# A change to a kernel

A Trainium2 kernel in raw Bass. Each change is traced through the code before it is run; then its result is given, and at the end why.

## The inputs

From the reference program:

~~~python
D_MODEL = 1024
BATCH = 1
SEQ = 512
DEPTH = 2
DEC_BATCH = 8
DEC_SEQ = 1
PAST_LEN = 4096
PAGE_SIZE = 128
MLA_HEADS = 8
Q_RANK = 384
KV_RANK = 256
NOPE_DIM = 64
ROPE_DIM = 32
V_DIM = 64
MLA_WIDTH = MLA_HEADS * V_DIM
ROPE_THETA = 10000.0
Q_BLOCK = 128
GMLP_GROUPS = 8
GMLP_CHUNK = 128
GMLP_WIDTH = 512
GMLP_GDIM = GMLP_WIDTH // GMLP_GROUPS
GLA_HEADS = 4
GLA_DK = 64
GLA_DV = 128
GLA_KW = GLA_HEADS * GLA_DK
GLA_VW = GLA_HEADS * GLA_DV
GLA_GATE_RANK = 16
GLA_TAU = 16.0
GLA_CHUNK = 64
N_BRANCH = 3
D_FF = ((8 * D_MODEL // 3 + 255) // 256) * 256
IN_SPLITS = (Q_RANK, KV_RANK, ROPE_DIM, GMLP_WIDTH, GMLP_WIDTH, GLA_KW, GLA_KW, GLA_VW,
             GLA_GATE_RANK, GLA_VW, N_BRANCH * D_MODEL)
D_IN = sum(IN_SPLITS)
kernel_name = 'hybrid_mla_gmlp_gla_decoder_step'
~~~

The reference program's inputs, by name, type and shape:

~~~text
x_prompt: float32 [1, 512, 1024]
x_sample: float32 [8, 1, 1024]
cache_ckv: float32 [2, 320, 128, 256]
cache_krope: float32 [2, 320, 128, 32]
state_gla: float32 [2, 8, 4, 64, 128]
page_table: int32 [8, 32]
g_mix: float32 [2, 1024]
w_in: float32 [2, 1024, 6320]
g_q: float32 [2, 384]
w_uq: float32 [2, 384, 8, 96]
g_kv: float32 [2, 256]
w_uk: float32 [2, 256, 8, 64]
w_uv: float32 [2, 256, 8, 64]
g_v: float32 [2, 512]
b_v: float32 [2, 512]
w_s: float32 [2, 8, 128, 128]
b_s: float32 [2, 8, 128]
w_a2: float32 [2, 16, 256]
b_a: float32 [2, 256]
g_gla: float32 [2, 128]
w_pa: float32 [2, 512, 1024]
w_pb: float32 [2, 512, 1024]
w_pc: float32 [2, 512, 1024]
w_o: float32 [2, 1024, 1024]
g_ffn: float32 [2, 1024]
w_gu: float32 [2, 1024, 5632]
w_down: float32 [2, 2816, 1024]
g_final: float32 [1024]
~~~

## The kernel

This version passes the check below. Parts that the changes do not touch are left out, as marked.

~~~python
import numpy as np
from contextlib import ExitStack
import concourse.bass as bass
from concourse import mybir
F32, F32R, BF16, I32 = mybir.dt.float32, mybir.dt.float32r, mybir.dt.bfloat16, mybir.dt.int32
ALU, ACT, AX = mybir.AluOpType, mybir.ActivationFunctionType, mybir.AxisListType
D, TP, TS, DEPTH, DEC = 1024, 512, 8, 2, 8
T, HT = TP + TS, (TP + TS) // 2
KD = D // 128
PAGE, NPG = 128, 32
H, QR, KVR, NOPE, ROPE = 8, 384, 256, 64, 32
GW, GH, GV = 512, 4, 128
# ... lines 13 to 16 left out
SC = float((NOPE + ROPE) ** -0.5)
NEG = -1e30
LEVELS = [16, 8, 4, 2, 1, 32, 64]
POFF = {3: 0, 0: 512, 2: 640, 1: 1024}
TOFF = {0: 0, 1: 512, 3: 896, 2: 1024}
G_MIX, G_Q, G_KV, G_V, B_V, B_A, G_GLA, G_FFN, G_FIN = 0, 8, 11, 13, 17, 21, 23, 24, 32
RAW_RING, W_RING, AHEAD = 5, 3, 2
K_SLOTS, V_SLOTS = 3, 6
KCOL = 2 * PAGE + PAGE * ROPE // 128
KEY_FILLERS = ("ga", "gg00", "gg01", "gq0", "gk0", "gv00", "gv01", "gq1", "gk1", "gv10", "gv11", "gg10", "gg11")
KEYS_FIRST = 2
# ... lines 28 to 33 stand in the diff
    inv = np.power(np.float32(10000.0), -np.arange(16, dtype=np.float32) * np.float32(2.0) / np.float32(32.0)).astype(np.float32)
    ang = (pos[None, :] * inv[:, None]).astype(np.float32)
    cos, sin = np.cos(ang), np.sin(ang)
    cos2, sin2 = np.concatenate([cos, cos]), np.concatenate([-sin, sin])
    one = np.ones((64, T), np.float32)
    rot = np.concatenate([one, cos2, sin2, cos2, sin2, one, cos2, cos2, cos2, cos2, sin2, sin2, sin2, sin2])
    rot = rot.reshape(4, 128, T).transpose(1, 0, 2).reshape(128, 4 * T)
    i = np.arange(128)
    ident = np.eye(128)
    neg = np.where(i[None, :] <= i[:, None], 0.0, NEG)
    tri = (i[:, None] <= i[None, :]).astype(np.float32)
# ... lines 45 to 71 left out
def host_slab(name, v, l):
# ... lines 73 to 79 left out
    if name == "uv":
        return rows(v["w_uv"], 0, 2, block(0, 512))
# ... lines 82 to 120 left out
def laid_out(v):
    v = {n: (x.reshape(DEPTH, x.shape[1], -1) if n in ("w_uq", "w_uk", "w_uv") else x) for n, x in v.items()}
    out = constants()
    out["gains"] = gain_columns(v)
    out["spatial"] = spatial_rows(v)
# ... lines 126 to 129 left out
    pages = v["cache_ckv"].shape[1]
    latent = v["cache_ckv"].reshape(DEPTH, pages, PAGE, 2, 128).transpose(0, 1, 4, 3, 2).reshape(DEPTH, pages, 128, 2 * PAGE)
    roped = v["cache_krope"].reshape(DEPTH, pages, 4, PAGE // 4, ROPE).transpose(0, 1, 2, 4, 3).reshape(DEPTH, pages, 128, PAGE // 4)
# ... lines 133 to 140 left out
    for n in ("state_gla", "w_uv"):
        out[n] = v[n]
    return out
class Signals:
# ... lines 145 to 155 left out
    def mark(self, key, event=None, by=1):
        sem = self.sem(key)
        self.count[key] += by
        self.last = (key, self.count[key])
        if event is not None:
            layer = -1 if event.split()[0] in ("raw", "whi", "wlo") else self.layer
            assert (layer, event) not in self.at, event
            self.at[layer, event] = self.last
        return sem, by
    def same(self, event, other):
        self.at[self.layer, event] = self.at[self.layer, other]
    def upto(self, event, layer=None):
        if not self.known:
            return self.sem("pages_loaded"), 16
        layer = self.layer if layer is None else layer
        key, value = self.known[layer, event] if (layer, event) in self.known else self.known[-1, event]
        return self.sem(key), value
# ... lines 173 to 175 left out
def plan():
# ... lines 177 to 215 left out
    for n, name in enumerate(KEY_FILLERS):
        lin(name)
        groups.extend(f"K{w // 4}" for w in range(KEY_START[n], KEY_START[n + 1]) if w % 4 == 0)
# ... lines 219 to 274 left out
def places(groups, narrow):
    at, before, held, turn = {}, {}, {}, 0
    first, used = {}, [-3, -3, -2, -2, -4, -4, -1, -1]
    for n, g in enumerate(groups):
        if prompt_banks(g):
            banks = prompt_banks(g)
        elif g[0] == "K" and g[1].isdigit():
# ... lines 282 to 303 left out
        before[g] = sorted({held[b] for b in banks if b in held}, key=groups.index)
# ... lines 305 to 321 left out
def trunk(nc, a, known):
    groups, slabs, narrow = plan()
    first_bank, before, ahead = places(groups, narrow)
# ... lines 325 to 327 left out
    with stack:
        S = Signals(nc, stack, known)
        mark, upto, own = S.mark, S.upto, S.own
        cursor = [(nc.sbuf_base + 31) // 32 * 32]
        top = [0]
        def sb(name, shape, dt=F32):
            size = int(np.prod(shape[1:])) * mybir.dt.size(dt)
            t = nc.alloc_sbuf_tensor_at(name, shape, dt, offset=cursor[0])
            cursor[0] += (size + 31) // 32 * 32
            top[0] = max(top[0], cursor[0])
            return t
# ... lines 339 to 343 left out
        cursor[0] = raw_at
# ... lines 345 to 354 left out
        lev = sb("lev", [128, 6, 32])
        gn = sb("gn", [128, 40])
        one1 = sb("one1", [128, 1])
        ptab = sb("ptab", [1, DEC * NPG], I32)
        tri, newm = sb("tri", [128, 128]), sb("newm", [128, 10])
        fixed = cursor[0]
        vf, uf = xT[:, 0:4, :], xT[:, 4:8, :]
        brh, brl = {}, {}
        cursor[0] = x_at
        brh[1], brl[1] = sb("hbh", [128, 4, T], F32R), sb("hbl", [128, 4, T], F32R)
        cursor[0] = x_at
# ... lines 366 to 371 stand in the diff
        after_acc = cursor[0]
        cursor[0] = mix_at
        ckvf, krot = sb("ckvf", [128, 2, T]), sb("krot", [128, T])
        cqf = sb("cqf", [128, 3, T])
        cursor[0] -= 6240
        P0 = sb("P0", [128, 1280])
        cursor[0] += 6240 - 5120
        rot = sb("rot", [128, 2, T])
        assert cursor[0] <= after_acc
        cursor[0] = after_acc
        smp, qsf = sb("smp", [8, 288]), sb("qsf", [128, H, TS])
# ... lines 383 to 395 left out
        qxh = [sb(f"qxh{e}", [128, T], F32R) for e in range(2)]
        qxl = [sb(f"qxl{e}", [128, T], F32R) for e in range(2)]
        after_heads = cursor[0]
        vh, vl = sb("vh", [128, 4, 512], F32R), sb("vl", [128, 4, 512], F32R)
        PTh = sb("PTh", [128, 1280], F32R)
        PTl = sb("PTl", [128, 1280], F32R)
        mx = [sb(f"mx{i}", [128, 4]) for i in range(2)]
        nmx = [sb(f"nmx{i}", [128, 4]) for i in range(2)]
        rsum = [sb(f"rsum{i}", [128, 4]) for i in range(2)]
        rrec = [sb(f"rrec{i}", [128, 4]) for i in range(2)]
        P = [P0, P1]
# ... lines 407 to 412 stand in the diff
        cursor[0] = tail_at
        wsT = sb("wsT", [128, 8, 128])
        bsb, w00 = sb("bsb", [128, 4, 128]), sb("w00", [128, 4])
        cursor[0] = tail_at
        gsig = [sb(f"gsig{i}", [128, T]) for i in range(2)]
        gtmp = sb("gtmp", [128, T])
        sn8, kn = sb("sn8", [128, DEC]), sb("kn", [128, 3, DEC])
        cursor[0] = sample_at
        wuvf = sb("wuvf", [128, 2, 512])
        Oacc, OT = sb("Oacc", [128, KVR]), sb("OT", [128, 2, 128])
        assert cursor[0] <= queries_at
        cursor[0] = queries_at
        qlz = sb("qlz", [128, 6, DEC, 32])
        ring_at = cursor[0]
        kpg = [sb(f"kpg{i}", [128, 4, 2, KCOL]) for i in range(K_SLOTS)]
        after_ring = cursor[0]
        assert ring_at + 4 * 8 * KCOL <= after_queries and cursor[0] <= after_heads
        cursor[0] = ring_at
        vpg = [sb(f"vpg{i}", [128, 4, KVR]) for i in range(V_SLOTS)]
# ... lines 432 to 434 left out
        cursor[0] = after_ring
        scs = sb("scs", [128, NPG * PAGE])
# ... lines 437 to 446 left out
        cursor[0] = fixed
# ... lines 448 to 450 left out
        assert cursor[0] <= mix_at
        cursor[0] = after_acc
        brh[2], brl[2] = sb("hch", [128, 4, T], F32R), sb("hcl", [128, 4, T], F32R)
        after_c = cursor[0]
        cursor[0] = sq_at
        ztok, stok = sb("ztok", [128, 4, 256]), sb("stok", [128, 4, 256])
        assert cursor[0] <= var_at
        cursor[0] = sq_at
        kvs = sb("kvs", [8, 3, 128])
        cursor[0] = var_at
        bts = [sb(f"bt{p}", [128, TP]) for p in range(2)]
        assert cursor[0] <= var_at + 4160
        cursor[0] = queries_at
        S0, S1 = sb("S0", [128, DEC, 128]), sb("S1", [128, DEC, 128])
        assert cursor[0] <= after_c
        cursor[0] = after_c
# ... lines 467 to 474 left out
        cursor[0] = after_ring
# ... lines 476 to 481 left out
        cursor[0] = ring_at + 4 * 1024 * V_SLOTS
        assert after_c + 5 * 4096 <= cursor[0]
        Salls = [sb("Sall0", [128, 5, 128])]
        cursor[0] = after_ring
        Salls.append(sb("Sall1", [128, 5, 128]))
        cursor[0] = mix_at
        mh = sb("mh", [128, KD, T], F32R)
        cursor[0] = after_c
        ml = sb("ml", [128, KD, T], F32R)
        cursor[0] = fixed
# ... lines 492 to 500 left out
        def halves(ap):
            return ap.rearrange("p (a b) -> p a b", a=2)
        def rows(w, l, k0, nk, c0, m):
            return w[bass.ds(l, 1), k0 * 128:(k0 + nk) * 128, c0:c0 + m].rearrange("a (k p) m -> p (a k) m", p=128)
        slab_at = np.concatenate([[0], np.cumsum([slab_columns(n) for n, _ in slabs])]).tolist()
        def slab(name, hi):
            nk = nk_of(name)
            i, n = S.layer * NS + si[name], slab_columns(name)
            return (wh[i % W_RING][:, 0:n] if hi else wl[i % RAW_RING][:, 0:n]).rearrange("p (k m) -> p k m", k=nk)
        def wait_slab_used(eng, who, i):
            l, i = i // NS, i % NS
# ... lines 512 to 517 stand in the diff
            n = slab_columns(slabs[i][0])
            act.dma_start(raw[g % RAW_RING][:, 0:n], a["wpack"][bass.ds(l, 1), :, slab_at[i]:slab_at[i] + n].rearrange("a p m -> p (a m)")).then_inc(*mark(f"raw_loaded{g % RAW_RING}", f"raw {g}", 16))
            S.last = last
        pool_pages = a["cache_keys"].shape[1]
        def page_numbers(engine, u):
            return nc.values_load_multi_w_load_instructions(
                ptab[0:1, 8 * u:8 * u + 8], engines=[engine], min_val=0, max_val=pool_pages - 1,
                skip_runtime_bounds_check_because="the table was clamped to the pool on the chip")[1]
        block = stack.enter_context(nc.Block())
        @block.vector
        def _(dve):
# ... lines 529 to 561 left out
            def normed(n, src, gain, dh, dl, prefix, place=None):
                pend = []
                for k in range(n):
# ... lines 565 to 571 left out
                    if len(pend) == 2:
                        kk, yy = pend.pop(0)
                        lo(f"{prefix}{kk}", [(dl[:, kk, :], yy, dh[:, kk, :])])
                for kk, yy in pend:
                    lo(f"{prefix}{kk}", [(dl[:, kk, :], yy, dh[:, kk, :])])
# ... lines 577 to 587 left out
            dve.wait_ge(*upto("ld ident"))
            dve.wait_ge(*own())
            dve.tensor_copy(identb[:, :], ident[:, :]).then_inc(*mark("setup_step"))
            dve.wait_ge(*upto("ld gains", 0))
            prev = None
            for k in range(8):
                dve.wait_ge(*upto(f"x in {k}"))
                y = scaled_row(xT, k, G_MIX, "h", -1)
                if prev is not None:
# ... lines 597 to 602 left out
            dve.tensor_scalar(ptab[:, :], ptab[:, :], 0, pool_pages - 1, ALU.max, ALU.min).then_inc(*mark("setup_step", "pages clamped"))
            dve.wait_ge(*upto("ld neg"))
            dve.tensor_copy(negb[:, :], P0[:, 0:128]).then_inc(*mark("setup_step", "negb"))
            dve.wait_ge(*upto("ld new"))
            dve.wait_ge(*own())
            for l in range(DEPTH):
# ... lines 609 to 618 left out
                dve.wait_ge(*upto("ld rot"))
# ... lines 620 to 625 left out
                dve.tensor_tensor(halves(krot[:, :]), pair("krB"), halves(rotk[:, 1, :]), ALU.mult).then_inc(*mark("dve_evac", "free krB"))
# ... lines 627 to 629 left out
                dve.tensor_tensor(krot[:, :], krt[:, :], krot[:, :], ALU.add).then_inc(*mark("dve_step"))
                dve.wait_ge(*own())
                dve.tensor_tensor(krot[:, :], krot[:, :], rs[:, :], ALU.mult).then_inc(*mark("value_ready", "krot"))
                lo("krot", [(kxl[0][64:128, :], krot[64:128, 0:TP], kxh[0][64:128, :]),
                            (kxl[1][0:64, :], krot[0:64, 0:TP], kxh[1][0:64, :])])
# ... lines 635 to 645 left out
                dve.tensor_copy(kn[:, 0:2, :], ckvf[:, :, TP:T])
                dve.tensor_copy(kn[:, 2, :], krot[:, TP:T]).then_inc(*mark("dve_evac", "kn"))
# ... lines 648 to 658 left out
                def keys(j):
# ... lines 660 to 699 left out
                def latent_queries():
                    dve.wait_ge(*upto("pe q7"))
                    dve.wait_ge(*upto("pe k3"))
                    dve.memset(qlz[:, :, :, :], 0.0).then_inc(*mark("dve_step"))
                    dve.wait_ge(*own())
                    dve.wait_ge(*upto("pe ql"))
                    for e in range(2):
                        for kk in range(6):
                            r, of = (slice(0, 128), e) if kk < 2 else (slice(32 * (kk - 2), 32 * (kk - 2) + 32), 1 - e)
                            src = bank("ql", of)[r, 32 * min(kk, 2):32 * min(kk, 2) + 32].rearrange("p (m b) -> p b m", m=4)
                            for g in range(2):
                                ins = dve.tensor_copy(qlz[r, kk, 4 * g:4 * g + 4, 8 * g + e:8 * g + 8:2], src[:, 4 * g:4 * g + 4, :])
# ... lines 712 to 715 left out
                keys(0)
# ... lines 717 to 721 left out
                for h in range(8):
# ... lines 723 to 729 left out
                    if h % 2 == 0 and h < 6:
                        keys((h + 2) // 2)
# ... lines 732 to 742 left out
                dve.wait_ge(*upto("ld ws"))
# ... lines 744 to 752 left out
                def key_maximum(n):
                    dve.wait_ge(*upto(f"free K{n}"))
                    dve.tensor_reduce(mxs[:, n:n + 1], scs[:, 512 * n:512 * n + 512], AX.X, ALU.max).then_inc(*mark("dve_evac", f"max K{n}"))
                def spatial():
                    dve.wait_ge(*upto("u scaled"))
                    pend = []
                    for i in range(4):
                        y = ynext()
                        dve.wait_ge(*own())
                        dve.tensor_scalar(y[:, TP:T], vf[:, i, TP:T], w00[:, i:i + 1], bsb[:, i, 0:1], ALU.mult, ALU.add).then_inc(*mark("dve_step"))
                        dve.wait_ge(*own())
                        dve.wait_ge(*upto(f"pe mx{i}"))
                        dve.tensor_tensor(y[:, 0:TP].rearrange("p (c t) -> p c t", c=4),
                                          bank(f"mx{i}").rearrange("p (c t) -> p c t", c=4),
                                          bsb[:, i, :].unsqueeze(1).broadcast_to([128, 4, 128]), ALU.add).then_inc(*mark("dve_evac", f"free mx{i}"))
                        dve.wait_ge(*upto(f"free mx{i}"))
                        dve.tensor_tensor(y[:, :], y[:, :], uf[:, i, :], ALU.mult).then_inc(*mark("value_ready", f"y hb{i}"))
                        pend.append((i, y))
                        if len(pend) == 2 or i == 3:
                            for ii, yy in (pend if i == 3 else [pend.pop(0)]):
                                dve.wait_ge(*upto(f"y hb{ii}"))
# ... lines 774 to 779 stand in the diff
                        dve.memset(ga[:, :], 1.0).then_inc(*mark("dve_step"))
                        dve.wait_ge(*own())
                        dve.wait_ge(*upto("pe ga"))
                        dve.tensor_tensor(halves(ga[0:16, :]), pair("ga")[0:16], halves(rs[0:16, :]), ALU.mult).then_inc(*mark("dve_evac", "free ga"))
                    elif name[:2] == "gq":
                        dve.wait_ge(*upto("ha kept"))
                        dve.wait_ge(*upto(f"pe {name}"))
# ... lines 787 to 792 stand in the diff
                    if n == 3:
                        dve.wait_ge(*upto("act uf"))
                        for i in range(4):
                            ins = dve.tensor_tensor(uf[:, i, :], uf[:, i, :], rs[:, :], ALU.mult)
                        ins.then_inc(*mark("dve_step", "u scaled"))
                    if n == 2:
                        dve.wait_ge(*upto("out ckv"))
# ... lines 800 to 807 stand in the diff
                dve.tensor_reduce(nms[:, 0:1], mxs[:, :], AX.X, ALU.max).then_inc(*mark("dve_step"))
                dve.wait_ge(*own())
                dve.tensor_scalar(nms[:, 1:2], nms[:, 0:1], -SC, None, ALU.mult).then_inc(*mark("value_ready", "nms"))
                def gate(j, m):
                    dve.wait_ge(*upto(f"pe g{j}{m}"))
                    dve.wait_ge(*own())
                    if (j, m) == (1, 0):
                        dve.wait_ge(*upto("lo hb3"))
                    dve.tensor_tensor(halves(gsig[m % 2][:, :]), pair(f"g{j}{m}"), halves(rs[:, :]), ALU.mult).then_inc(*mark("gate_scaled", f"gate {j}{m}"))
                def merged(j, m):
                    dve.wait_ge(*upto(f"sig {j}{m}"))
# ... lines 819 to 863 left out
                for c in range(8):
                    if c:
                        gate(1, c)
                    if c < 7:
                        if c:
                            dve.wait_ge(*upto(f"read V{8 * c - 1}"))
# ... lines 870 to 906 left out
                def sample_output():
                    dve.wait_ge(*upto("pe oh"))
                    src = bank("oh")[:, 0:64].rearrange("p (m e b) -> p e m b", e=2, b=8)
                    for e in range(2):
                        r = slice(64 * e, 64 * e + 64)
                        ins = dve.tensor_copy(ysm[r, :, :], src[r, e, :, :])
                    ins.then_inc(*mark("dve_evac", "free oh"))
                    for k in range(2):
                        rows = brl[0][:, 2 * k:2 * k + 2, 0:TP]
                        lo(f"ha{k}", [(rows, rows.bitcast(F32), brh[0][:, 2 * k:2 * k + 2, 0:TP])])
# ... lines 917 to 1040 left out
                for m in range(8):
# ... lines 1042 to 1047 left out
                    if prev is not None:
# ... lines 1049 to 1060 left out
                for m in range(8):
# ... lines 1062 to 1066 left out
                    if prev is not None:
# ... lines 1068 to 1071 left out
                for f in range(KF):
# ... lines 1073 to 1080 left out
                    if prev is not None:
# ... lines 1082 to 1091 left out
                for m in range(8):
# ... lines 1093 to 1097 left out
                    if l + 1 < DEPTH:
                        if m == 0:
                            dve.wait_ge(*upto("ld gains", l + 1))
                        y = scaled_row(xT, m, G_MIX, "h", l)
                        if prev is not None:
                            lo(f"h{m - 1}", [(hl[:, m - 1, :], prev[:, :], hh[:, m - 1, :])])
                        prev = y
                if prev is not None:
# ... lines 1106 to 1120 left out
        def _(act):
# ... lines 1122 to 1174 left out
            for l in range(DEPTH):
# ... lines 1176 to 1191 left out
                hi("krot", [(kxh[0][64:128, :], krot[64:128, 0:TP]), (kxh[1][0:64, :], krot[0:64, 0:TP])], ["krot"])
# ... lines 1193 to 1225 left out
                def output(h):
                    r = slice(64 * (h % 2), 64 * (h % 2) + 64)
                    act.wait_ge(*upto(f"pe o{h}"))
                    act.activation(oa[r, h // 2, :], bank(f"o{h}")[r, :], ACT.Copy).then_inc(*mark("act_evac", f"free o{h}"))
# ... lines 1230 to 1234 left out
                act.wait_ge(*upto("x kept"))
# ... lines 1236 to 1267 left out
                def key_scores(n):
                    act.wait_ge(*upto(f"pe K{n}"))
                    act.activation(scs[:, 512 * n:512 * n + 512], bank(f"K{n}"), ACT.Copy).then_inc(*mark("act_evac", f"free K{n}"))
                def gate(j, m):
                    weights(si[f"g{j}{m}"])
                    act.wait_ge(*upto(f"gate {j}{m}"))
                    act.activation(gsig[m % 2][:, :], gsig[m % 2][:, :], ACT.Sigmoid).then_inc(*mark("act_step", f"sig {j}{m}"))
                def branch_c(name):
                    if name[:2] == "gg":
                        act.wait_ge(*upto(f"free {name}"))
                        dst = sgs[int(name[2])][:, int(name[3]), :]
# ... lines 1279 to 1292 stand in the diff
                    act.activation(scs[:, 512 * c:512 * c + 512], scs[:, 512 * c:512 * c + 512], ACT.Exp, bias=nms[:, 1:2], scale=SC,
                                   accum_out=lc[:, c:c + 1]).then_inc(*mark("act_evac", f"exps {c}"))
                    if c == 1:
                        weights(si["g10"])
                act.wait_ge(*upto("zmin"))
                act.activation(stok[:, :, :].rearrange("p (a c) d -> p a (c d)", a=2), pair("at", 512), ACT.Abs).then_inc(*mark("act_evac", "free at"))
                act.wait_ge(*upto("zmin s"))
                act.activation(zsm[:, 1, :], bank("as")[:, 0:16], ACT.Abs).then_inc(*mark("act_evac", "free as"))
                for tile, scale, func, bias in ((stok, -1.0, ACT.Exp, 0.0), (stok, 1.0, ACT.Ln, one1[:, :])):
                    act.wait_ge(*own())
                    act.activation(tile[:, :, :], tile[:, :, :], func, bias=bias, scale=scale)
# ... lines 1304 to 1385 left out
                for n in range(7):
# ... lines 1387 to 1390 left out
                    if n == 0:
                        for k in range(2):
                            rows = brl[0][:, 2 * k:2 * k + 2, 0:TP].bitcast(F32)
                            hi(f"ha{k}", [(brh[0][:, 2 * k:2 * k + 2, 0:TP], rows)], ["ha back"])
# ... lines 1395 to 1433 left out
                for m in range(8):
                    y = ynext()
                    weights(si[f"P2{m}"])
                    if prev is not None:
# ... lines 1438 to 1457 left out
                for f in range(KF):
# ... lines 1459 to 1463 left out
                    if prev is not None:
# ... lines 1465 to 1483 left out
        def _(pe):
# ... lines 1485 to 1499 left out
            def linear(g, parts, xh, xl, c0=0, full=T, ready=None):
# ... lines 1501 to 1503 left out
                for n in parts:
                    pe.wait_ge(*upto(f"wlo {S.layer * NS + si[n]}"))
                    for k in range(nk_of(n)):
# ... lines 1507 to 1509 left out
                        if full == T:
                            for b in range(2):
                                c = slice(HT * b, HT * b + HT)
# ... lines 1513 to 1516 left out
                    if n != parts[-1]:
                        ins.then_inc(*mark("slab_read", f"read {n}"))
# ... lines 1519 to 1550 left out
            for l in range(DEPTH):
# ... lines 1552 to 1573 left out
                for i, g in enumerate(("v01", "v23")):
# ... lines 1575 to 1578 left out
                    for b in range(2):
                        c = slice(128 * (2 * i + b), 128 * (2 * i + b) + 128)
# ... lines 1581 to 1585 left out
                pe.wait_ge(*upto("ld ident"))
                pe.wait_ge(*upto("krot"))
                for k in range(2):
                    turn(bank("smpT")[0:8, 128 * k:128 * k + 128], ckvf[:, k, TP:T])
                turn(bank("smpT")[0:8, 256:384], krot[:, TP:T]).then_inc(*mark("group_ready", "pe smpT"))
# ... lines 1591 to 1594 left out
                def scores(h):
# ... lines 1596 to 1602 left out
                    for i, g, b, c in ((3, "a", 0, 0), (0, "a", 1, 0), (2, "a", 1, 128), (1, "b", 0, 0)):
                        out = bank(f"s{h}{g}", b)
                        qc, w = slice(128 * i, 128 * i + 128), 128 * (i + 1)
# ... lines 1606 to 1626 left out
                def pv(h):
# ... lines 1628 to 1630 left out
                    m = slice(128 * (h // 2), 128 * (h // 2) + 128)
# ... lines 1632 to 1636 left out
                def latent_queries():
                    begin("ql")
                    pe.wait_ge(*upto("ld wukT"))
                    pe.wait_ge(*upto("qs 7"))
                    for m in range(4):
                        for kk in range(2):
                            for e in range(2):
                                r = slice(64 * e, 64 * e + 64)
                                out = bank("ql", e)[:, 32 * kk + 8 * m:32 * kk + 8 * m + 8]
                                ins = pe.matmul(out, wukT[r, m, kk, :], qsf[r, 2 * m + e, :], start=True, stop=True)
                        for e in range(2):
                            r = slice(64 - 64 * e, 128 - 64 * e)
# ... lines 1649 to 1651 left out
                def new_scores():
                    begin("Sn")
                    pe.wait_ge(*upto("free ql"))
                    pe.wait_ge(*upto("kn"))
                    for g in range(2):
                        for kk in range(3):
                            for bj in range(4):
                                ins = pe.matmul(bank("Sn")[32 * bj:32 * bj + 32, 0:8], qlz[:, kk, 4 * g + bj, :], kn[:, kk, :],
                                                start=(g, kk) == (0, 0), stop=(g, kk) == (1, 2))
# ... lines 1661 to 1670 left out
                pe.wait_ge(*upto("lo krot"))
# ... lines 1672 to 1690 left out
                    else:
                        sums("bv", 4)
                        new_scores()
                    if h % 2 == 0 and h < 6:
                        key((h + 2) // 2)
                    turn_probs(h, "b")
                    if h + 3 < 8:
                        query(h + 3)
                def keys(w):
                    g, n = w % 2, w // 4
                    if w % 4 == 0:
# ... lines 1702 to 1717 stand in the diff
                        ins.then_inc(*mark("group_ready", f"pe K{n}"))
                        S.same(f"read K{w}", f"pe K{n}")
                def turn_scores(c):
                    begin(f"pt{c}n")
                    pe.wait_ge(*upto(f"exps {c}"))
                    for q in range(4):
                        ins = turn(bank(f"pt{c}n")[:, 128 * q:128 * q + 128], scs[:, 512 * c + 128 * q:512 * c + 128 * q + 128])
                    ins.then_inc(*mark("group_ready", f"pe pt{c}n"))
                def values(col):
                    c = col // 4
                    pe.wait_ge(*upto(f"free pt{c}n"))
                    for g in range(2):
                        u = 2 * col + g
                        pe.wait_ge(*upto(f"values {u}"))
                        for bj in range(4):
                            r = slice(32 * bj, 32 * bj + 32)
                            ins = pe.matmul(bank("O")[r, 256 * g:256 * g + 256], pT[c % 2][:, col % 4, r],
                                            vpg[u % V_SLOTS][:, bj, :], start=False, stop=u == 63)
                        if u < 63:
                            ins.then_inc(*mark("values_read", f"read V{u}"))
# ... lines 1738 to 1749 left out
                def mix_tokens():
                    pe.wait_ge(*upto("wsT"))
                    pe.wait_ge(*upto("free vt23"))
                    for i in range(4):
                        begin(f"mx{i}")
                        for e in range(2):
                            r = slice(64 * e, 64 * e + 64)
# ... lines 1757 to 1761 left out
                for unit in range(KEYS_FIRST):
                    keys(unit)
                pv(7)
                for n, name in enumerate(KEY_FILLERS):
                    begin(name)
                    pe.wait_ge(*upto(f"wlo {l * NS + si[name]}"))
                    for k in range(8):
                        for b in range(2):
                            c = slice(HT * b, HT * b + HT)
# ... lines 1771 to 1774 left out
                        if k in KEY_STEPS[n]:
                            keys(KEY_START[n] + KEY_STEPS[n].index(k))
# ... lines 1777 to 1782 left out
                pe.wait_ge(*upto("ld wa2"))
# ... lines 1784 to 1797 left out
                for bj in range(4):
                    r = slice(32 * bj, 32 * bj + 32)
# ... lines 1800 to 1827 left out
                def sample_output():
                    begin("oh")
                    pe.wait_ge(*upto("free Ot"))
                    pe.wait_ge(*upto("ld wuvf"))
                    for h in range(8):
                        for k in range(2):
                            x = OT[:, k, :].rearrange("p (j r) -> p r j", j=4)[:, h:16:8, :]
                            ins = pe.matmul(bank("oh")[:, 8 * h:8 * h + 8].rearrange("p (g j) -> p g j", g=2),
                                            wuvf[:, k, 128 * (h // 2):128 * (h // 2) + 128], x, start=k == 0, stop=k == 1)
                    ins.then_inc(*mark("group_ready", "pe oh"))
                def level(i):
# ... lines 1839 to 1842 left out
                    for c in range(4):
                        for h in range(0, 128, max(32, 2 * L)):
                            for e in range(2):
                                r, t = slice(64 * e, 64 * e + 64), 128 * c + h
# ... lines 1847 to 1857 left out
                def sample_update(p):
                    begin(f"Us{p}")
                    pe.wait_ge(*upto(f"Vsel {p}"))
                    for e in range(2):
                        r = slice(64 * e, 64 * e + 64)
# ... lines 1863 to 1866 left out
                def sample_read(p):
                    begin(f"os{p}")
                    pe.wait_ge(*upto(f"free Us{p}"))
                    for e in range(2):
                        r = slice(64 * e, 64 * e + 64)
# ... lines 1872 to 1874 left out
                def outputs(p):
# ... lines 1876 to 1879 left out
                    for e in range(2):
                        r = slice(64 * e, 64 * e + 64)
                        for c in range(4):
                            t = slice(128 * c, 128 * c + 128)
# ... lines 1884 to 1894 left out
                for p in range(2):
                    begin(f"D{p}")
                    for c in range(4):
                        for h in range(0, 128, 32):
                            for e in range(2):
                                r, t = slice(64 * e, 64 * e + 64), slice(128 * c + h, 128 * c + h + 32)
# ... lines 1901 to 1938 left out
                for p in range(2):
# ... lines 1940 to 1942 left out
                    for e in range(2):
                        r = slice(64 * e, 64 * e + 64)
# ... lines 1945 to 1980 left out
        def _(sp):
            S.last = None
            S.enter(-1)
            sp.dma_start(ident[:, :], a["c_ident"]).then_inc(*mark("ident_loaded", "ld ident", 16))
            S.enter(0)
            sp.dma_start(gn[:, :], a["gains"][0:1, :, :].rearrange("a p c -> p (a c)")).then_inc(*mark("gains_loaded", "ld gains", 16))
# ... lines 1987 to 1989 left out
            sp.dma_start(P0[:, 0:128], a["c_neg"]).then_inc(*mark("neg_loaded", "ld neg", 16))
# ... lines 1991 to 1993 left out
            sp.dma_start(newm[:, :], a["c_new"]).then_inc(*mark("new_loaded", "ld new", 16))
            for l in range(DEPTH):
                S.enter(l)
                if l:
                    sp.wait_ge(*upto("y f7", l - 1))
                    sp.dma_start(gn[:, :], a["gains"][bass.ds(l, 1), :, :].rearrange("a p c -> p (a c)")).then_inc(*mark("gains_loaded", "ld gains", 16))
                    sp.wait_ge(*upto("pe dn7", l - 1))
                sp.dma_start(rot[:, :, :], a["c_rot"][:, 0:2 * T].rearrange("p (a t) -> p a t", a=2)).then_inc(*mark("rot_loaded", None, 16))
                sp.dma_start(rotk[:, :, :], a["c_rot"][:, 2 * T:4 * T].rearrange("p (a t) -> p a t", a=2)).then_inc(*mark("rot_loaded", "ld rot", 16))
# ... lines 2003 to 2007 left out
                sp.dma_start(a["x_keep"], xT[:, :, :]).then_inc(*mark("x_kept", "x kept", 16))
                sp.dma_start(wsT[:, :, :], a["w_sT"][bass.ds(l, 1), :, :, :].rearrange("a s g t -> s (a g) t")).then_inc(*mark("ws_loaded", None, 16))
                sp.dma_start(bsb[:, :, :], a["spatial"][bass.ds(l, 1), :, 0:512].rearrange("a p (g t) -> p (a g) t", g=4)).then_inc(*mark("ws_loaded", None, 16))
                sp.dma_start(w00[:, :], a["spatial"][bass.ds(l, 1), :, 512:516].rearrange("a p c -> p (a c)")).then_inc(*mark("ws_loaded", "ld ws", 16))
                sp.wait_ge(*upto("y ckvn1"))
                sp.dma_start(a["new_ckv_prompt"][bass.ds(l, 1), :, :, :].rearrange("a p k t -> p (a k) t"), ckvf[:, :, 0:TP]).then_inc(*mark("ckv_stored", "out ckv", 16))
                sp.wait_ge(*upto("krot"))
                sp.dma_start(a["new_krope_prompt"][bass.ds(l, 1), :, :].rearrange("a p t -> p (a t)"), krot[0:32, 0:TP]).then_inc(*mark("kr_stored", "out kr", 16))
                sp.wait_ge(*upto("free smpT"))
                sp.dma_start(a["new_ckv_sample"][bass.ds(l, 1), :, 0, :].rearrange("a b r -> b (a r)"), smp[:, 0:256]).then_inc(*mark("smp_stored", None, 16))
                sp.dma_start(a["new_krope_sample"][bass.ds(l, 1), :, 0, :].rearrange("a b r -> b (a r)"), smp[:, 256:288]).then_inc(*mark("smp_stored", "out smp", 16))
                sp.wait_ge(*upto("out ckv"))
                sp.wait_ge(*upto("out kr"))
                sp.wait_ge(*upto("lo krot"))
                sp.wait_ge(*upto("kn"))
                sp.dma_start(wukT[:, :, :, :], a["w_ukT"][bass.ds(l, 1), :, :].rearrange("a p (m k c) -> p (a m) k c", k=2, m=4)).then_inc(*mark("wuk_loaded", None, 16))
                sp.dma_start(fold[:, :, :], a["c_fold"].rearrange("p (a b) -> p a b", a=2)).then_inc(*mark("wuk_loaded", "ld wukT", 16))
                sp.wait_ge(*upto("pe q7"))
                sp.wait_ge(*upto("pe k3"))
                sp.wait_ge(*upto("pages clamped"))
                for i in range(16):
# ... lines 2029 to 2047 stand in the diff
                for i in range(16):
# ... lines 2049 to 2059 stand in the diff
                for p in range(2):
                    sp.wait_ge(*upto(f"free Us{p}"))
                    sp.dma_start(a["new_gla_sample"][bass.ds(l, 1), :, 2 * p:2 * p + 2, :, :].rearrange("a b h k v -> (a h k) b v"), S1[:, :, :]).then_inc(*mark("gla_s_stored", f"out S1 {p}", 16))
                    if p == 0:
                        sp.dma_start(S0[:, :, :], a["state_gla"][bass.ds(l, 1), :, 2:4, :, :].rearrange("a b h k v -> (a h k) b v")).then_inc(*mark("s0_loaded", "S0 1", 16))
                for p in range(2):
                    sp.wait_ge(*upto(f"free U{p}"))
                    sp.dma_start(a["new_gla_prompt"][bass.ds(l, 1), 0, 2 * p:2 * p + 2, :, :].rearrange("a h k v -> (a h k) v"), Salls[p][:, 4, :]).then_inc(*mark("gla_stored", f"out Sall {p}", 16))
                sp.wait_ge(*upto("pe P07"))
                sp.dma_start(xT[:, :, :], a["x_keep"]).then_inc(*mark("x_back", "x back", 16))
                sp.wait_ge(*upto("out smp"))
# ... lines 2071 to 2078 left out
        def _(pool):
            S.enter(-1)
            pool.wait_ge(*upto("pages clamped"))
            for l in range(DEPTH):
                S.enter(l)
                S.last = None
                pool.wait_ge(*upto("pe nq"))
                pool.wait_ge(*upto("root n1"))
                for k in range(4):
                    pool.wait_ge(*upto(f"free v{k}"))
                    pool.tensor_tensor(vf[:, k, :], vf[:, k, :], rs[:, :], ALU.mult).then_inc(*mark("pool_step"))
                    if k == 0:
                        continue
                    pool.wait_ge(*own())
# ... lines 2093 to 2115 stand in the diff
                                *mark(f"values_too_loaded{u % V_SLOTS}", f"values {u}" if bj == 3 else None, 16))
                for p in range(2):
                    pool.wait_ge(*upto(f"free Ks{p}"))
                    if p:
                        pool.wait_ge(*upto("pe Us0"))
                    for e in range(2):
                        ins = pool.tensor_tensor(Vsel[:, e, :, :],
                                                 kvs[:, 1 + e, :].unsqueeze(1).broadcast_to([8, 8, 128]),
                                                 ident[0:8, 0:8].unsqueeze(2).broadcast_to([8, 8, 128]), ALU.mult)
                    ins.then_inc(*mark("sample_values", f"Vsel {p}"))
                pool.wait_ge(*upto("pe Us1"))
# ... lines 2127 to 2131 left out
_INS = ["x_prompt", "x_sample", "cache_ckv", "cache_krope", "state_gla", "page_table", "g_mix", "w_in", "g_q", "w_uq",
        "g_kv", "w_uk", "w_uv", "g_v", "b_v", "w_s", "b_s", "w_a2", "b_a", "g_gla", "w_pa", "w_pb", "w_pc", "w_o",
# ... lines 2134 to 2138 left out
def kernel(**inputs):
# ... lines 2140 to 2149 left out
    for _ in range(2):
# ... lines 2151 to 2155 left out
        a["ha_keep"] = nc.dram_tensor("ha_keep", (128, 4, TP), _mybir.dt.float32, kind="Internal").ap()
# ... lines 2157 to 2162 left out
    kr = o["new_krope_prompt"].transpose(0, 2, 1).reshape(DEPTH, 1, TP, ROPE)
    vs = o["new_gmlp_v_sample"].transpose(0, 3, 2, 1).reshape(DEPTH, DEC, 1, GW)
    return (y[None, 0:TP], y[TP:, None], ckv, kr, o["new_gla_prompt"], o["new_ckv_sample"], o["new_krope_sample"],
            o["new_gla_sample"], vs)
~~~

## The check

Each version is built for the chip and then run in the instruction-level simulator with its race detector on. The run must end, and the outputs must be finite and agree with the reference within bounds. A version can fail by a data race, a semaphore race, a deadlock, NaN or inf, wrong values, a read of memory that it has not written, or a refusal by the build. The simulator fills memory that was never written with NaN and refuses most reads of bytes that still belong to an earlier tile.

## Change 1, to the kernel above

~~~diff
--- before.py
+++ after.py
@@ -28,6 +28,8 @@
 KEY_STEPS = [(2, 5, 7) if n % 3 == 1 else (3, 7) for n in range(len(KEY_FILLERS))]
 KEY_START = [KEYS_FIRST + sum(len(s) for s in KEY_STEPS[:n]) for n in range(len(KEY_FILLERS) + 1)]
 KEYS_DONE = {next(n for n in range(len(KEY_FILLERS)) if KEY_START[n + 1] >= 4 * k + 4): k for k in range(8)}
+KEY_SLOT = [w % 4 if w < 12 else (w - 12) % K_SLOTS for w in range(32)]
+KEY_HOLDER = [max((v for v in range(w) if KEY_SLOT[v] == KEY_SLOT[w]), default=None) for w in range(32)]
 PROMPT_FILLERS = {0: "v3", 1: "u0", 2: "u1", 3: "u2", 6: "u3"}
 def constants():
     pos = np.concatenate([np.arange(TP), np.full(TS, NPG * PAGE)]).astype(np.float32)
@@ -366,6 +368,7 @@
         brh[0], brl[0] = sb("hah", [128, 4, T], F32R), sb("hal", [128, 4, T], F32R)
         cursor[0] = fixed
         oa = sb("oa", [128, 4, TP])
+        kx_most = sb("kx_most", [128, 7, KCOL])
         mix_at = fixed + 16640
         cursor[0] = mix_at
         macc = sb("macc", [128, KD, T])
@@ -407,6 +410,8 @@
         tail_at = cursor[0]
         cursor[0] = mix_at
         wukT = sb("wukT", [128, 4, 2, 128])
+        cursor[0] = mix_at + 4160
+        kx_last = sb("kx_last", [128, 1, KCOL])
         cursor[0] = mix_at + 6240
         vtok = sb("vtok", [128, 4, 512])
         assert cursor[0] <= after_acc
@@ -512,6 +517,18 @@
             name, last = slabs[i]
             is_last = i + 1 >= NS or slabs[i + 1][1] != last
             eng.wait_ge(*upto(f"pe {last}" if is_last else f"read {name}", l))
+        def key_page(w, bj, q):
+            s = KEY_SLOT[w]
+            if s < K_SLOTS:
+                return kpg[s][:, bj, q, :]
+            return kx_most[:, 2 * bj + q, :] if 2 * bj + q < 7 else kx_last[:, 0, :]
+        def key_pages(w, bj):
+            s = KEY_SLOT[w]
+            if s < K_SLOTS:
+                return [(slice(0, 2), kpg[s][:, bj, :, :])]
+            if bj < 3:
+                return [(slice(0, 2), kx_most[:, 2 * bj:2 * bj + 2, :])]
+            return [(slice(0, 1), kx_most[:, 6:7, :]), (slice(1, 2), kx_last[:, :, :])]
         def load_slab(act, g):
             last = S.last
             l, i = g // NS, g % NS
@@ -774,6 +791,8 @@
                                 lo(f"hb{ii}", [(brl[1][:, ii, :], yy[:, :], brh[1][:, ii, :])])
                 for n, name in enumerate(KEY_FILLERS):
                     weights(si[name])
+                    if n == 5:
+                        spatial()
                     if n in KEYS_DONE:
                         key_maximum(KEYS_DONE[n])
                     if name == "ga":
@@ -787,6 +806,8 @@
                         dve.scalar_tensor_tensor(halves(gqs[int(name[2])][:, :]), pair(name), 0.125, halves(rs[:, :]), ALU.mult, ALU.mult).then_inc(*mark("dve_evac", f"free {name}"))
                     else:
                         p, e = int(name[2]), int(name[-1])
+                        if name == "gv00":
+                            dve.wait_ge(*upto("read K11"))
                         dst = {"gk": gks[p][:, :], "gv": gvs[p][:, e, :], "gg": sgs[p][:, e, :]}[name[:2]]
                         dve.wait_ge(*upto(f"pe {name}"))
                         dve.tensor_tensor(halves(dst), pair(name), halves(rs[:, :]), ALU.mult).then_inc(*mark("dve_evac", f"free {name}"))
@@ -800,8 +821,6 @@
                         dve.wait_ge(*upto("out kr"))
                         for k, g in enumerate(("vt01", "vt23")):
                             evac(g, vtok[:, 2 * k:2 * k + 2, :], pair(g, 512))
-                    if n == 5:
-                        spatial()
                 dve.tensor_reduce(mxs[:, 8:9], sn8[:, :], AX.X, ALU.max).then_inc(*mark("dve_step"))
                 dve.wait_ge(*own())
                 dve.wait_ge(*upto("max K7"))
@@ -1279,14 +1298,14 @@
                         act.activation(dst, dst, ACT.Silu).then_inc(*mark("act_step", f"silu {name}"))
                 for n, name in enumerate(KEY_FILLERS):
                     weights(si[name])
-                    if n in KEYS_DONE:
-                        key_scores(KEYS_DONE[n])
-                    branch_c(name)
                     if n == 5:
                         act.wait_ge(*upto("out vs"))
                         for i in range(4):
                             y = ynext()
                             hi(f"hb{i}", [(brh[1][:, i, :], y[:, :])], [f"y hb{i}"])
+                    if n in KEYS_DONE:
+                        key_scores(KEYS_DONE[n])
+                    branch_c(name)
                 act.wait_ge(*upto("nms"))
                 act.activation(sn8[:, :], sn8[:, :], ACT.Exp, bias=nms[:, 1:2], scale=SC, accum_out=lc[:, 8:9]).then_inc(*mark("act_evac", "exps n"))
                 for c in range(8):
@@ -1702,16 +1721,17 @@
                         begin(f"K{n}")
                     c = 256 * (w // 2 % 2)
                     out = bank(f"K{n}")[:, c:c + 256].rearrange("p (a c) -> p a c", a=2)
-                    pages = kpg[w % K_SLOTS]
                     pe.wait_ge(*upto(f"keys {w}"))
                     for kk in range(2):
                         for bj in range(4):
-                            ins = pe.matmul(out[32 * bj:32 * bj + 32, :, :], qlz[:, kk, 4 * g + bj, :],
-                                            pages[:, bj, :, PAGE * kk:PAGE * kk + PAGE], start=(g, kk) == (0, 0), stop=False)
+                            for q, pages in key_pages(w, bj):
+                                ins = pe.matmul(out[32 * bj:32 * bj + 32, q, :], qlz[:, kk, 4 * g + bj, :],
+                                                pages[:, :, PAGE * kk:PAGE * kk + PAGE], start=(g, kk) == (0, 0), stop=False)
                     for t in range(4):
                         for bj in range(4):
-                            ins = pe.matmul(out[32 * bj:32 * bj + 32, :, 32 * t:32 * t + 32], qlz[:, 2 + t, 4 * g + bj, :],
-                                            pages[:, bj, :, 2 * PAGE:KCOL], start=False, stop=(g, t) == (1, 3))
+                            for q, pages in key_pages(w, bj):
+                                ins = pe.matmul(out[32 * bj:32 * bj + 32, q, 32 * t:32 * t + 32], qlz[:, 2 + t, 4 * g + bj, :],
+                                                pages[:, :, 2 * PAGE:KCOL], start=False, stop=(g, t) == (1, 3) and q.stop == 2)
                     if w % 4 < 3:
                         ins.then_inc(*mark("keys_read", f"read K{w}"))
                     else:
@@ -2029,19 +2049,20 @@
                     numbers = page_numbers(mybir.EngineType.SP, 2 * i)
                     w = 2 * i
                     if i == 1:
+                        sp.wait_ge(*upto("free o5"))
+                        sp.dma_start(a["ha_keep"][:, 0:3, :], oa[:, 0:3, :]).then_inc(*mark("ha_kept", None, 16))
                         sp.wait_ge(*upto("pe s7b"))
                     if i == 3:
                         sp.wait_ge(*upto("free o7"))
                         sp.dma_start(wa2[:, :], a["w_a2"][bass.ds(l, 1), :, :].rearrange("a r c -> r (a c)")).then_inc(*mark("wa2_loaded", "ld wa2", 16))
-                        sp.dma_start(a["ha_keep"], oa[:, :, :]).then_inc(*mark("ha_kept", "ha kept", 16))
-                        sp.dma_start(wuvf[:, :, :], a["w_uv"][bass.ds(l, 1), :, :].rearrange("a (k p) m -> p (a k) m", p=128)).then_inc(*mark("wuvf_loaded", "ld wuvf", 16))
-                    if w >= K_SLOTS:
-                        sp.wait_ge(*upto(f"read K{w - K_SLOTS}"))
+                        sp.dma_start(a["ha_keep"][:, 3:4, :], oa[:, 3:4, :]).then_inc(*mark("ha_kept", "ha kept", 16))
+                    if KEY_HOLDER[w] is not None:
+                        sp.wait_ge(*upto(f"read K{KEY_HOLDER[w]}"))
                     for q in range(2):
                         for bj in range(4):
-                            sp.dma_start(kpg[w % K_SLOTS][:, bj, q, :],
+                            sp.dma_start(key_page(w, bj, q),
                                          a["cache_keys"][bass.ds(l, 1), bass.ds(numbers[4 * q + bj], 1), :, :].rearrange("a n p c -> p (a n c)")).then_inc(
-                                *mark(f"keys_loaded{w % K_SLOTS}", f"keys {w}" if q and bj == 3 else None, 16))
+                                *mark(f"keys_loaded{KEY_SLOT[w]}", f"keys {w}" if q and bj == 3 else None, 16))
                     if i == 5:
                         sp.wait_ge(*upto("vn"))
                         sp.dma_start(a["new_gmlp_v_sample"][bass.ds(l, 1), :, :, :].rearrange("a p k b -> p (a k) b"), vf[:, :, TP:T]).then_inc(*mark("vs_stored", "out vs", 16))
@@ -2049,11 +2070,12 @@
                     numbers = page_numbers(mybir.EngineType.SP, 2 * i)
                     for q in range(2):
                         u = 4 * i + 2 * q
-                        sp.wait_ge(*upto({0: "read K30", 2: "read K31", 4: "read K31"}[u] if u < V_SLOTS else f"read V{u - V_SLOTS}"))
+                        sp.wait_ge(*upto({0: "read K29", 2: "read K30", 4: "read K31"}[u] if u < V_SLOTS else f"read V{u - V_SLOTS}"))
                         for bj in range(4):
                             sp.dma_start(vpg[u % V_SLOTS][:, bj, :],
                                          a["cache_vals"][bass.ds(l, 1), bass.ds(numbers[4 * q + bj], 1), :, :].rearrange("a n p r -> p (a n r)")).then_inc(
                                 *mark(f"values_loaded{u % V_SLOTS}", f"values {u}" if bj == 3 else None, 16))
+                sp.dma_start(wuvf[:, :, :], a["w_uv"][bass.ds(l, 1), :, :].rearrange("a (k p) m -> p (a k) m", p=128)).then_inc(*mark("wuvf_loaded", "ld wuvf", 16))
                 sp.dma_start(S0[:, :, :], a["state_gla"][bass.ds(l, 1), :, 0:2, :, :].rearrange("a b h k v -> (a h k) b v")).then_inc(*mark("s0_loaded", "S0 0", 16))
                 sp.wait_ge(*upto("pe P17"))
                 sp.dma_start(brl[0][:, :, 0:TP].bitcast(F32), a["ha_keep"]).then_inc(*mark("ha_back", "ha back", 16))
@@ -2093,23 +2115,25 @@
                     pool.tensor_tensor(sq[0][:, :], vf[:, 0, :] if k == 1 else sq[0][:, :], vf[:, k, :], ALU.add).then_inc(*mark("pool_step", "v summed" if k == 3 else None))
                 pool.wait_ge(*upto("pe q7"))
                 pool.wait_ge(*upto("pe k3"))
-                for i in range(16):
-                    numbers = page_numbers(mybir.EngineType.Pool, 2 * i + 1)
-                    w = 2 * i + 1
-                    if i == 0:
+                pool.wait_ge(*upto("out kr"))
+                pool.wait_ge(*upto("lo krot"))
+                pool.wait_ge(*upto("kn"))
+                for w in [3, 1] + list(range(5, 32, 2)):
+                    numbers = page_numbers(mybir.EngineType.Pool, w)
+                    if w == 1:
                         pool.wait_ge(*upto("pe s7b"))
-                    if w >= K_SLOTS:
-                        pool.wait_ge(*upto(f"read K{w - K_SLOTS}"))
+                    if KEY_HOLDER[w] is not None:
+                        pool.wait_ge(*upto(f"read K{KEY_HOLDER[w]}"))
                     for q in range(2):
                         for bj in range(4):
-                            pool.dma_start(kpg[w % K_SLOTS][:, bj, q, :],
+                            pool.dma_start(key_page(w, bj, q),
                                            a["cache_keys"][bass.ds(l, 1), bass.ds(numbers[4 * q + bj], 1), :, :].rearrange("a n p c -> p (a n c)")).then_inc(
-                                *mark(f"keys_too_loaded{w % K_SLOTS}", f"keys {w}" if q and bj == 3 else None, 16))
+                                *mark(f"keys_too_loaded{KEY_SLOT[w]}", f"keys {w}" if q and bj == 3 else None, 16))
                 for i in range(16):
                     numbers = page_numbers(mybir.EngineType.Pool, 2 * i + 1)
                     for q in range(2):
                         u = 4 * i + 2 * q + 1
-                        pool.wait_ge(*upto({1: "read K30", 3: "read K31", 5: "read K31"}[u] if u < V_SLOTS else f"read V{u - V_SLOTS}"))
+                        pool.wait_ge(*upto({1: "read K29", 3: "read K30", 5: "read K31"}[u] if u < V_SLOTS else f"read V{u - V_SLOTS}"))
                         for bj in range(4):
                             pool.dma_start(vpg[u % V_SLOTS][:, bj, :],
                                            a["cache_vals"][bass.ds(l, 1), bass.ds(numbers[4 * q + bj], 1), :, :].rearrange("a n p r -> p (a n r)")).then_inc(
~~~

### Trace

1. The diff in order:
   - `KEY_SLOT` and `KEY_HOLDER` give a slot and a previous occupant per key unit. They replace `w % K_SLOTS`.
   - `kx_most` [128,7,288] follows `oa` at `fixed`. `kx_last` [128,1,288] sits at `mix_at + 4160`.
   - `key_page` and `key_pages` give the load and read views.
   - DVE: `spatial()` moves ahead of the n == 5 evacuations, and `gv00` waits on `read K11`.
   - ACT: the `hb` block moves ahead of `key_scores` at n == 5.
   - PE: the key matmuls loop over `key_pages`.
   - SP: `ha_keep` is stored in two parts, keys use new slots and semaphores, the waits of values 0 and 2 change, and `wuvf` loads later.
   - Pool: three added waits, key order 3, 1, 5, ..., and changed waits for values 1 and 3.

2. Slots. KCOL = 256 + 32 = 288. For w < 12 the slots are 0,1,2,3 repeating. w = 12 gives 0, 13 gives 1, 14 gives 2, 15 gives 0. The holders are 0–3: none; 4: 0; 11: 7; 12: 8; 13: 9; 14: 10; 15: 12. The last ones are 29: (17)%3 = 2, 30: 18%3 = 0, 31: 19%3 = 1, with holders 26, 27, 28. Every reload of a slot waits for the read of its predecessor, which closes reuse among keys.

3. Semaphores. Slot 3 holds w = 3, 7, 11, all on Pool, under `keys_too_loaded3`. Slot 0 uses `keys_loaded0` for even w and `keys_too_loaded0` for 15, 21, 27. Each unit adds 8 × 16 = 128, and the next unit on that semaphore is issued only after a read that followed the full count. Does loading 3 before 1 mix counts? They have different names, so no.

4. Space for the new slot. `oa` takes 4·512·4 = 8192 bytes, and `kx_most` takes 7·288·4 = 8064, ending at fixed + 16256, below `mix_at` = fixed + 16640. `kx_last` takes 1152 bytes, from mix_at + 4160 to 5312. `wukT` ends at 4096 and `vtok` starts at 6240. The range of `kx_last` is `krot`'s, since `ckvf` takes 4160 bytes. Its readers are the krope store, the high and low splits, `kn` and the `smpT` transpose. Pool waits on `out kr`, `lo krot` and `kn`, and `pe q7` comes after `smpT` in PE order. The skill's PSUM page says matmuls complete in program order, which closes the transpose. The placement of `gvs` is left out; the new wait of `gv00` on `read K11` covers an overlap with `kx_most`, as 11 is the last unit of slot 3.

5. First use of the slots. Slot 1 waits for `pe s7b` on Pool at w == 1. Slot 2 waits for it on SP at i == 1. Slot 0 needs only `pe q7` and `pe k3`, and lies within the query area by the assert. This is ordered.

6. Key matmuls. Slots 0–2 yield one slice(0,2) with `kpg[s][:, bj, :, :]`, [128,2,288], so the operands are [128,2,128] and match the output. For slot 3, bj = 3 splits into pages 0 and 1, with outputs [32,1,128]. Does a split matmul with `start` clear its own first page? Slot 3 holds only odd w, so g = 1 and `start` is False. `stop` is set only on the second piece; the skill's PSUM page says `last_mm` has no observable effect.

7. `ha_keep`. `free o5` covers heads 0 to 5, which are `oa[:, 0:3]`. The last plane waits for `free o7`. `ha kept` is the full count of both, 32 per layer. `free o5` needs from SP only DMAs issued ahead of this wait, so SP cannot cycle there. `wuvf` is loaded after values 62, which waits for `read V56`; its reader `sample_output` comes after the values and waits on `ld wuvf`. That closes.

8. The n == 5 move. KEY_START is 2,4,7,9,11,14,16, so K3 completes at n = 5. ACT waits for `out vs`, issued by SP at i = 5 after key 10, which needs `read K6`, a unit of n = 1. No cycle shows through that path. DVE's `spatial` waits on `pe mx{i}`; the PE call site of `mix_tokens` and its banks are left out, so a cycle through bank holders can be neither shown nor excluded.

9. Value waits. `vpg` and `kpg` both start at `ring_at`. A key slot is 4·2·288·4 = 9216 bytes: slot 0 is [0, 9216), slot 1 [9216, 18432), slot 2 [18432, 27648). A value slot is 4·256·4 = 4096 bytes: vpg0 [0, 4096), vpg1 [4096, 8192), vpg2 [8192, 12288), vpg3 [12288, 16384), vpg4 [16384, 20480), vpg5 [20480, 24576).
   - u = 0 and u = 1 lie in slot 0, whose last unit is w = 30 (step 2). Both now wait for `read K29`.
   - u = 2 and u = 3 touch slot 1, whose last unit is w = 31. Both now wait for `read K30`.
   - u = 4 and u = 5 wait for `read K31`, which is enough.

10. Does another wait order values 0 after the reads of keys 30? On SP, the last wait before it is for key 30 itself: `read K27`. Then `read K29` passes as soon as PE finishes unit 29, and PE runs `keys(30)` after that, reading `kpg[0]`. SP writes `vpg[0]` over the same bytes at that moment. Nor does SP wait for `keys 30` to land: both are DMAs of one queue, and the skill's DMA page says two DMAs through one engine are not ordered. On Pool, the last key wait is `read K28`, so values 1 against unit 30 and values 3 against unit 31 are equally open.

11. Would (w − 12) % 3 shift the slots so that 29 is in slot 0? 12 is a multiple of 3, so the map for w ≥ 12 equals w % 3, the former one. The former waits K30, K30, K31, K31 matched it; the new ones are one unit early.

12. Weighing. The value loads overlap unread key pages in both layers, with no ordering edge on any schedule. A race detector meets this whatever the timing; wrong scores could follow but come second. The hidden bank holders of the `spatial` move leave a smaller chance of a hang. The forecast is a data race between the first value loads and the last key units.

Verdict before the run: it fails with a data race (chance of passing: 4 in 100).

### Result

The version read memory that it had not written, or went out of bounds.

~~~text
RuntimeError: Attempt to read data for sbuf tensor kpg0_139 (id: 96) accessed memory that's potentially conflicting with
  - vpg0_142 (line 337, 
~~~

## Trying a fix

Steps 9 and 10 found it: the refused read of `kpg0_139` (id 96) is unit 30's, over bytes of `vpg0_142`, value 0's slot, allocated at line 337. The message is cut there. Values 0, 1 need `read K30`; 2, 3 need `read K31`, on both queues.

~~~diff
--- before.py
+++ after.py
@@ -2071,5 +2071,5 @@
                     for q in range(2):
                         u = 4 * i + 2 * q
-                        sp.wait_ge(*upto({0: "read K29", 2: "read K30", 4: "read K31"}[u] if u < V_SLOTS else f"read V{u - V_SLOTS}"))
+                        sp.wait_ge(*upto({0: "read K30", 2: "read K31", 4: "read K31"}[u] if u < V_SLOTS else f"read V{u - V_SLOTS}"))
                         for bj in range(4):
                             sp.dma_start(vpg[u % V_SLOTS][:, bj, :],
@@ -2134,5 +2134,5 @@
                     for q in range(2):
                         u = 4 * i + 2 * q + 1
-                        pool.wait_ge(*upto({1: "read K29", 3: "read K30", 5: "read K31"}[u] if u < V_SLOTS else f"read V{u - V_SLOTS}"))
+                        pool.wait_ge(*upto({1: "read K30", 3: "read K31", 5: "read K31"}[u] if u < V_SLOTS else f"read V{u - V_SLOTS}"))
                         for bj in range(4):
                             pool.dma_start(vpg[u % V_SLOTS][:, bj, :],
~~~

Units 30 and 31 are the last in slots 0 and 1, so each value load now follows every key read of its bytes, `vpg2` across both included. No count or address changes, and neither read waits for a value, so no cycle arises. The run reached unit 30, past the n == 5 move, which makes a hang there unlikely. A hidden overlap of `kx_most`, `kx_last` or the later `wuvf` load remains the main risk. Chance of passing: 84 in 100.

The patched version passed the check.

The run confirms that the restored waits of values 0 to 3 clear the refusal and that the rest of change 1 passes; the patched version was not run on a chip. The patch cures the fault. It gives up only the one-unit-earlier start of values 0 to 3, and values 4 and 5 need no mending. No run tested the Pool hunk apart from the SP hunk, so the need for it rests on the byte ranges.

## Why change 1 failed

The check refused a key read of bytes that a value tile had taken. A value tile laid over key slots may be loaded only after the last key read of every byte it covers. The order comes from the code, and before the change the waits of values 0 to 3 supplied it.

A chip would be exposed too (not run). The Trainium skill's overview says engines run in parallel and synchronize only through semaphores, so value rows could replace keys before they are read.

The trace in hindsight. The cause was found: steps 9 to 11 give the last units and the waits that are one unit early. The class was wrong. Step 12 said "A race detector meets this whatever the timing", without asking which test meets the fault first. `kpg0` and `vpg0` are different tensors over the same bytes. The check as stated refuses a read of bytes that still belong to an earlier tile, and the message shows such a refusal for a key tile's read of bytes that a value tile had taken. The byte ranges of step 9 pointed to that refusal before the run. Whether the race detector would also object was not shown.

The possible hang left open in step 8 did not occur: the patched version keeps that move and passes.

To carry over. When a change renumbers ring slots or edits the waits of another tile laid over the ring, compute the last reader of every overlapped byte. If two differently named tiles share the bytes, consider a refused read as well as a race.
